# Warm-up operand, layer-1 norm broadcast in float32r, and separate first-level HGRN operand tiles, with their slot accounting

A Trainium2 kernel in Tile, reviewed for correctness before it was run.

## The reference

~~~python
import jax, jax.numpy as jnp
from jax import lax
import numpy as np
D_MODEL = 1024
BATCH = 1
SEQ = 256
DEPTH = 2
MEM_LEN = 256
GROUP_WIDTH = D_MODEL // 2
D_MIX = 3 * GROUP_WIDTH
MOBA_HEAD_DIM = 64
MOBA_HEADS = GROUP_WIDTH // MOBA_HEAD_DIM
MOBA_BLOCK = 256
MOBA_TOPK = 3
MOBA_Q_CHUNK = 16
HGRN_HEAD_DIM = 128
HGRN_HEADS = GROUP_WIDTH // HGRN_HEAD_DIM
HGRN_CHUNK = 64
MEM_HEAD_DIM = 128
MEM_HEADS = GROUP_WIDTH // MEM_HEAD_DIM
ROPE_THETA = 500000.0
ROPE_DIM = MOBA_HEAD_DIM // 4
NORM_EPS = 1e-6
IN_COLS = 3 * GROUP_WIDTH + 3 * GROUP_WIDTH + GROUP_WIDTH + D_MIX
kernel_name = "hymba_moba_hgrn2_memxattn_block"
def rms_norm(x, g):
    xf = x.astype(jnp.float32)
    y = xf * lax.rsqrt(jnp.mean(xf * xf, axis=-1, keepdims=True) + NORM_EPS)
    return (y * g.astype(jnp.float32)).astype(x.dtype)
def partial_rope(x, positions):
    half = ROPE_DIM // 2
    inv_freq = ROPE_THETA ** (-jnp.arange(half, dtype=jnp.float32) / half)
    ang = positions.astype(jnp.float32)[..., None] * inv_freq
    cos = jnp.cos(ang)[:, :, None, :]
    sin = jnp.sin(ang)[:, :, None, :]
    xr = x[..., :ROPE_DIM].astype(jnp.float32)
    x1, x2 = xr[..., :half], xr[..., half:]
    rot = jnp.concatenate([x1 * cos - x2 * sin, x2 * cos + x1 * sin], axis=-1).astype(x.dtype)
    return jnp.concatenate([rot, x[..., ROPE_DIM:]], axis=-1)
def moba_attention(q, k, v):
    B, S, H, D = q.shape
    BLK, QC = MOBA_BLOCK, MOBA_Q_CHUNK
    nb = -(-S // BLK)
    pad = nb * BLK - S
    topk = min(MOBA_TOPK, nb)
    kbh = jnp.pad(k, ((0, 0), (0, pad), (0, 0), (0, 0))).reshape(B, nb, BLK, H, D).transpose(0, 3, 1, 2, 4)
    vbh = jnp.pad(v, ((0, 0), (0, pad), (0, 0), (0, 0))).reshape(B, nb, BLK, H, D).transpose(0, 3, 1, 2, 4)
    kmean = jnp.mean(kbh.astype(jnp.float32), axis=3)
    scale = D ** -0.5
    nqc = S // QC
    qch = q.reshape(B, nqc, QC, H, D).transpose(1, 0, 3, 2, 4)
    bi = jnp.arange(B)[:, None, None, None]
    hi = jnp.arange(H)[None, :, None, None]
    blk_ids = jnp.arange(nb)
    def one_chunk(args):
        ci, qi = args
        start = ci * QC
        own = start // BLK
        qpos = start + jnp.arange(QC)
        gate = jnp.einsum('bhqd,bhnd->bhqn', qi.astype(jnp.float32), kmean)
        gate = jnp.where(blk_ids < own, gate, -jnp.inf)
        _, sel = lax.top_k(gate, topk)
        sel_ok = sel < own
        k_sel = kbh[bi, hi, sel]
        v_sel = vbh[bi, hi, sel]
        s_sel = jnp.einsum('bhqd,bhqkld->bhqkl', qi, k_sel).astype(jnp.float32) * scale
        s_sel = jnp.where(sel_ok[..., None], s_sel, -jnp.inf).reshape(B, H, QC, topk * BLK)
        k_own = lax.dynamic_index_in_dim(kbh, own, axis=2, keepdims=False)
        v_own = lax.dynamic_index_in_dim(vbh, own, axis=2, keepdims=False)
        kpos = own * BLK + jnp.arange(BLK)
        s_own = jnp.einsum('bhqd,bhld->bhql', qi, k_own).astype(jnp.float32) * scale
        s_own = jnp.where(kpos[None, :] <= qpos[:, None], s_own, -jnp.inf)
        p = jax.nn.softmax(jnp.concatenate([s_sel, s_own], axis=-1), axis=-1).astype(v.dtype)
        p_sel = p[..., :topk * BLK].reshape(B, H, QC, topk, BLK)
        p_own = p[..., topk * BLK:]
        return (jnp.einsum('bhqkl,bhqkld->bhqd', p_sel, v_sel)
                + jnp.einsum('bhql,bhld->bhqd', p_own, v_own))
    o = lax.map(one_chunk, (jnp.arange(nqc), qch))
    return o.transpose(1, 0, 3, 2, 4).reshape(B, S, H, D)
def hgrn2_chunkwise(q, f_logit, i, lb):
    B, S, H, DK = q.shape
    DV = i.shape[-1]
    C = HGRN_CHUNK
    NC = S // C
    fl = f_logit.astype(jnp.float32)
    qf = jax.nn.silu(q.astype(jnp.float32))
    log_f = jnp.logaddexp(jnp.log(lb), jnp.log1p(-lb) + jax.nn.log_sigmoid(fl))
    kf = (1.0 - lb) * jax.nn.sigmoid(-fl)
    vf = i.astype(jnp.float32)
    def to_chunks(t):
        return t.reshape(B, NC, C, H, t.shape[-1]).transpose(1, 0, 3, 2, 4)
    causal = jnp.tril(jnp.ones((C, C), dtype=bool))
    def step(state, inp):
        qc, lfc, kc, vc = inp
        A = jnp.cumsum(lfc, axis=2)
        diff = A[:, :, :, None, :] - A[:, :, None, :, :]
        decay = jnp.exp(jnp.where(causal[:, :, None], diff, -jnp.inf))
        scores = jnp.einsum('bhtd,bhtsd,bhsd->bhts', qc, decay, kc)
        o = (jnp.einsum('bhts,bhsv->bhtv', scores, vc)
             + jnp.einsum('bhtd,bhdv->bhtv', qc * jnp.exp(A), state))
        A_end = A[:, :, -1:, :]
        state = (jnp.exp(A_end[:, :, 0, :])[..., None] * state
                 + jnp.einsum('bhsd,bhsv->bhdv', kc * jnp.exp(A_end - A), vc))
        return state, o
    s0 = jnp.zeros((B, H, DK, DV), jnp.float32)
    _, o = lax.scan(step, s0, (to_chunks(qf), to_chunks(log_f), to_chunks(kf), to_chunks(vf)))
    return o.transpose(1, 0, 3, 2, 4).reshape(B, S, H, DV)
def memory_attention(q, k, v):
    scale = q.shape[-1] ** -0.5
    s = jnp.einsum('bshd,bmhd->bhsm', q, k).astype(jnp.float32) * scale
    p = jax.nn.softmax(s, axis=-1).astype(v.dtype)
    return jnp.einsum('bhsm,bmhd->bshd', p, v)
def setup_inputs(seed: int = 0) -> dict:
    key = jax.random.key(seed)
    ks = jax.random.split(key, 14)
    f32 = jnp.float32
    def gain(k, shape):
        return 1.0 + 0.02 * jax.random.normal(k, shape, f32)
    return {
        "x": jax.random.normal(ks[0], (BATCH, SEQ, D_MODEL), f32),
        "mem": jax.random.normal(ks[1], (BATCH, MEM_LEN, D_MODEL), f32),
        "positions": jnp.tile(jnp.arange(SEQ, dtype=jnp.int32)[None, :], (BATCH, 1)),
        "norm_g": gain(ks[2], (DEPTH, D_MODEL)),
        "w_in": jax.random.normal(ks[3], (DEPTH, D_MODEL, IN_COLS), f32) * D_MODEL ** -0.5,
        "w_out": jax.random.normal(ks[4], (DEPTH, D_MIX, D_MODEL), f32) * D_MIX ** -0.5,
        "moba_q_norm": gain(ks[5], (DEPTH, MOBA_HEAD_DIM)),
        "moba_k_norm": gain(ks[6], (DEPTH, MOBA_HEAD_DIM)),
        "hgrn_lb_logits": 0.5 * jax.random.normal(ks[7], (DEPTH, GROUP_WIDTH), f32),
        "hgrn_o_norm": gain(ks[8], (DEPTH, HGRN_HEAD_DIM)),
        "mem_norm_g": gain(ks[9], (DEPTH, D_MODEL)),
        "w_mem_kv": jax.random.normal(ks[10], (DEPTH, D_MODEL, 2 * GROUP_WIDTH), f32) * D_MODEL ** -0.5,
        "mem_q_norm": gain(ks[11], (DEPTH, MEM_HEAD_DIM)),
        "mem_k_norm": gain(ks[12], (DEPTH, MEM_HEAD_DIM)),
    }
def reference(x, mem, positions, norm_g, w_in, w_out, moba_q_norm, moba_k_norm, hgrn_lb_logits,
              hgrn_o_norm, mem_norm_g, w_mem_kv, mem_q_norm, mem_k_norm):
    B, S, _ = x.shape
    M = mem.shape[1]
    G = GROUP_WIDTH
    lb_all = jnp.cumsum(jax.nn.softmax(hgrn_lb_logits.astype(jnp.float32), axis=0), axis=0)
    lb_all = lb_all - lb_all[0:1]
    split_points = [G * n for n in range(1, 8)]
    for l in range(DEPTH):
        h = rms_norm(x, norm_g[l])
        proj = h @ w_in[l]
        q_a, k_a, v_a, q_h, f_h, i_h, q_m, z = jnp.split(proj, split_points, axis=-1)
        qa = partial_rope(rms_norm(q_a.reshape(B, S, MOBA_HEADS, MOBA_HEAD_DIM), moba_q_norm[l]), positions)
        ka = partial_rope(rms_norm(k_a.reshape(B, S, MOBA_HEADS, MOBA_HEAD_DIM), moba_k_norm[l]), positions)
        va = v_a.reshape(B, S, MOBA_HEADS, MOBA_HEAD_DIM)
        o_a = moba_attention(qa, ka, va).reshape(B, S, G)
        o_h = hgrn2_chunkwise(q_h.reshape(B, S, HGRN_HEADS, HGRN_HEAD_DIM),
                              f_h.reshape(B, S, HGRN_HEADS, HGRN_HEAD_DIM),
                              i_h.reshape(B, S, HGRN_HEADS, HGRN_HEAD_DIM),
                              lb_all[l].reshape(HGRN_HEADS, HGRN_HEAD_DIM))
        o_h = rms_norm(o_h, hgrn_o_norm[l]).astype(x.dtype).reshape(B, S, G)
        kv_m = rms_norm(mem, mem_norm_g[l]) @ w_mem_kv[l]
        k_m, v_m = jnp.split(kv_m, 2, axis=-1)
        km = rms_norm(k_m.reshape(B, M, MEM_HEADS, MEM_HEAD_DIM), mem_k_norm[l])
        vm = v_m.reshape(B, M, MEM_HEADS, MEM_HEAD_DIM)
        qm = rms_norm(q_m.reshape(B, S, MEM_HEADS, MEM_HEAD_DIM), mem_q_norm[l])
        o_m = memory_attention(qm, km, vm).reshape(B, S, G)
        y = jnp.concatenate([o_a, o_h, o_m], axis=-1) * jax.nn.silu(z)
        x = x + y @ w_out[l]
    return x
_drawn_inputs = setup_inputs
def setup_inputs(seed=0):
    import zlib
    import numpy as np
    out = dict(_drawn_inputs(seed))
    spreads = {}
    factors = {'norm_g': 3.959,
     'moba_q_norm': 8.0,
     'moba_k_norm': 8.0,
     'hgrn_lb_logits': 3.071,
     'hgrn_o_norm': 6.325,
     'mem_norm_g': 8.0,
     'mem_q_norm': 8.0,
     'mem_k_norm': 8.0}
    for name, (base, spread) in spreads.items():
        noise = np.random.default_rng([zlib.crc32(name.encode()), seed]).standard_normal(out[name].shape)
        drawn = base * np.exp(spread * noise) if base else spread * noise
        out[name] = __import__('jax').numpy.asarray(drawn.astype(out[name].dtype))
    for name, factor in factors.items():
        out[name] = (out[name] * factor).astype(out[name].dtype)
    return out
~~~

## The kernel before

This version passed the check below.

Parts that the change does not touch are left out, as marked.

~~~python
import math
from contextlib import ExitStack, nullcontext
from fractions import Fraction
import numpy as np
import concourse.bass as bass
import concourse.tile as tile
from concourse import mybir
from concourse._compat import with_exitstack
from concourse.masks import make_identity
F32 = mybir.dt.float32
F32R = mybir.dt.float32r
BF = mybir.dt.bfloat16
I32 = mybir.dt.int32
U8 = mybir.dt.uint8
AF = mybir.ActivationFunctionType
OP = mybir.AluOpType
AX = mybir.AxisListType
PS = bass.MemoryType.PSUM
D = 1024
S = 256
DEPTH = 2
G = 512
NCOL = 10 * G
DMIX = 3 * G
EPS = 1e-6
THETA = 500000.0
HALF = 8
NEG = -1e30
MAGIC = 1.5 * 2.0 ** 23
QA, KA, VA, QH, FH, IH, QM, ZA, ZH, ZM = range(10)
GR_MEM, GR_NORM, GR_LB, GR_O, GR_MQ, GR_MK = 0, 16, 32, 40, 42, 44
NG = 46
G0 = 48
A_, H_, M_ = 0, 1, 2
RAW_BUFS, WH_BUFS, WL_BUFS = 4, 4, 3
DMA_AHEAD, H_AHEAD, L_AHEAD = 5, 4, 2
WARM = 17
KT_ORDER = (4, 5, 6, 7, 0, 1, 2, 3, 8, 9, 10, 11)
@with_exitstack
def hymba_kernel(ctx: ExitStack, tc: tile.TileContext, front, x, x_t, mem, mem_t, positions, w_in, w_out, w_mem_kv,
                 moba_g, out):
    nc = tc.nc
    cst = ctx.enter_context(tc.tile_pool(name="cst", bufs=1))
    sb = ctx.enter_context(tc.tile_pool(name="sb", bufs=1))
    psum = ctx.enter_context(tc.tile_pool(name="psum", bufs=1, space=PS))
    def dram(t, off, ap):
        return bass.AP(tensor=t.tensor, offset=t.offset + off, ap=ap)
    def acc_tile():
        return psum.tile([128, 512], F32, name="acc", tag="acc", bufs=4)
    held = {"sd": 0, "P": 0, "PTh": 0, "PTl": 0}
    room_of = {"sd": 4, "P": 2, "PTh": 1, "PTl": 1}
    def room(what, n=1):
        while held[what] + n > room_of[what]:
            yield
    def take(*whats):
        for w in whats:
            yield from room(w)
        while any(held[w] >= room_of[w] for w in whats):
            yield
        for w in whats:
            held[w] += 1
    def side_tile():
        held["sd"] += 1
        assert held["sd"] <= 4
        return psum.tile([128, 512], F32, name="sd", tag="sd", bufs=4)
    def rel(what="sd", n=1):
        held[what] -= n
    def small(name, n):
        return sb.tile([128, n], F32, name=name, tag=name, bufs=2)
# ... lines 70 to 76 left out
    KV = 2 * G
# ... lines 78 to 81 left out
    for l in range(DEPTH):
# ... lines 83 to 85 left out
        for c in (KA, QA, IH, ZH, ZA, ZM, QM, VA):
            (add_a if c in (ZA, ZM) else add_b)(w_in, base + c * G * D)
        for kt in KT_ORDER:
            chunks.append(("A", dram(w_out, (l * DMIX + kt * 128) * D, [[D, 128], [1, D]]), None))
# ... lines 90 to 93 left out
    def pin(ins):
        tc.keep_in_program_order(ins)
    def load(dst, src):
        tc.keep_in_program_order(nc.sync.dma_start(dst, src))
    def dma_to(n):
        while st["dma"] < min(n, len(chunks)):
            i = st["dma"]
            ap = chunks[i][1]
            raws[i] = sb.tile([128, 1024], F32, name="wr", tag="wr", bufs=RAW_BUFS)
            load(raws[i], ap)
            st["dma"] += 1
    def parts(i):
        return (slice(0, 512), slice(512, 1024)) if i < 3 else (slice(0, 1024),)
    def h_to(n):
        while st["h"] < min(n, len(chunks)):
            i = st["h"]
            off = 16 if chunks[i][0] == "A" else 0
            whs[i] = sb.tile([128, 1088], F32R, name="wh", tag="wh", bufs=WH_BUFS)[:, off:off + 1024]
            g = chunks[i][2]
            if g is None:
                ins = nc.scalar.copy(whs[i], raws[i])
                if i == 12:
                    pin(ins)
            else:
                for sl in parts(i):
                    nc.scalar.activation(whs[i][:, sl], raws[i][:, sl], AF.Copy, scale=gT[:, g:g + 1])
            st["h"] += 1
    def l_to(n):
        while st["l"] < min(n, len(chunks)):
            i = st["l"]
            off = 16 if chunks[i][0] == "A" else 0
            wls[i] = sb.tile([128, 1088], F32R, name="wl", tag="wl", bufs=WL_BUFS)[:, off:off + 1024]
            g = chunks[i][2]
# ... lines 127 to 136 left out
    T = {}
# ... lines 138 to 153 left out
    def slot(first):
# ... lines 155 to 159 left out
        step()
    def mm(o, a, b, s, e):
        nc.tensor.matmul(o, lhsT=a, rhs=b, start=s, stop=e)
    def mm_row(o, a, b):
        tc.keep_in_program_order(nc.tensor.matmul(o, lhsT=a, rhs=b, start=True, stop=True))
    def group_b(th, tl):
        acc = [acc_tile() for _ in range(2)]
        for c in range(4):
            i = st["c"]
            for j in range(2):
# ... lines 170 to 179 left out
                if not (c == 3 and j == 1):
                    slot(j == 1)
        return acc
    def group_kv(th, tl, km, vm, home):
        while home is side_tile and held["sd"] > 2:
            step()
        acc = [[a() for _ in range(2)] for a in (home, acc_tile)]
        def part(c, g):
            i = c + c0
            wH, wL = whs[i][:, g * 512:(g + 1) * 512], wls[i][:, g * 512:(g + 1) * 512]
            for t in range(2):
                ts = slice(t * 128, (t + 1) * 128)
                mm(acc[g][t], th[:, c, ts], wH, c == 0, False)
                mm(acc[g][t], tl[:, c, ts], wH, False, False)
                mm(acc[g][t], th[:, c, ts], wL, False, c == 7)
        def fin():
            i = st["c"]
# ... lines 197 to 210 left out
        for c in (6, 7):
            part(c, 1)
            fin()
            if c == 7:
                spawn(vm(acc[1]))
            slot(True)
    def group_a(thl, each):
        for h in range(4):
# ... lines 219 to 222 left out
            for k in range(8):
                wH, wL = whs[i][:, k * 128:(k + 1) * 128], wls[i][:, k * 128:(k + 1) * 128]
                mm(o, wH, thl[:, k, 0], k == 0, False)
                mm(o, wH, thl[:, k, 1], False, False)
                mm(o, wL, thl[:, k, 0], False, k == 7)
                if k == 3:
                    slot(False)
            st["c"] += 1
            del whs[i], wls[i], raws[i]
            if h % 2:
                spawn(each(h - 1, acc))
            slot(True)
    g0 = cst.tile([128, G0 + 256], F32, name="gT")
    gT = g0[:, 0:NG]
    raws[0] = sb.tile([128, 1024], F32, name="wr", tag="wr", bufs=RAW_BUFS)
    mw = {i: sb.tile([128, 1280], F32, name=f"mw{i}", tag=t, bufs=1) for i, t in ((1, "k2"), (2, "y2"), (3, "hq0"))}
# ... lines 239 to 241 left out
    mraw = sb.tile([128, 4, 256], F32, name="mraw", tag="hq1", bufs=1)
    memr = [sb.tile([128, D], F32, name="memr", tag="P", bufs=2) for t in range(2)]
    held["P"] += 2
    xs = sb.tile([128, 8, S], F32, name="xs")
    zT = {br: sb.tile([128, 1024], F32, name=f"zT{br}") for br in (A_, M_)}
    xr = [zT[A_], zT[M_]]
    pos_i = cst.tile([128, 2], I32, name="pos_i")
    mg = sb.tile([128, 2, 2, 64], F32, name="mg", tag="hT1", bufs=1)
# ... lines 250 to 261 left out
        load(xs[:, 4 * h:4 * h + 4], dram(x_t, h * 128 * 1024, [[1024, 128], [1, 1024]]))
    dma_to(11)
    for t in range(2):
        load(memr[t], dram(mem, t * 128 * D, [[D, 128], [1, D]]))
    def g_loads():
        while "hT0" not in done:
            yield
        load(pos_i, dram(positions, 0, [[2, 128], [1, 2]]))
        load(mg, dram(moba_g, 0, [[0, 128], [1, 256]]))
    zb = cst.tile([128, 256], BF, name="zb")
    nc.vector.memset(zb, 0.0)
    dm = cst.tile([128, 1], F32, name="dm")
    nc.vector.memset(dm, 0.0)
    nc.scalar.activation(dm, dm, AF.Sin)
    pt = side_tile()
    for _ in range(WARM):
        mm(pt[:, :256], zb[:, :128], zb, True, True)
    rel()
    ident = cst.tile([128, 128], F32, name="ident")
    make_identity(nc, ident)
    pw = cst.tile([128, 16], F32, name="pw")
    nc.gpsimd.memset(pw, -0.5)
    invf = (np.float64(THETA) ** (-np.arange(HALF) / HALF)).astype(np.float32)
    fr = cst.tile([128, HALF], F32, name="fr")
    for j in range(HALF):
        nc.gpsimd.memset(fr[:, j:j + 1], float(invf[j]))
    si = cst.tile([128, 1], I32, name="si")
    nc.gpsimd.iota(si, pattern=[[1, 1]], base=0, channel_multiplier=1)
    mTh = sb.tile([128, 8, 256], F32R, name="mTh")
    mTl = sb.tile([128, 8, 256], F32R, name="mTl")
    def m_split(k0, k1):
        if k0 < 4:
            src = (mw[k0][:, 0:256] if k0 else g0[:, G0:])[:, None, :]
        else:
            src = mraw[:, k0 - 4:k1 - 4]
        nc.scalar.copy(mTh[:, k0:k1], src)
        nc.vector.tensor_tensor(mTl[:, k0:k1], src, mTh[:, k0:k1].bitcast(F32), op=OP.subtract)
    def g_msplit():
        for k in (2, 3, 4, 6):
# ... lines 301 to 309 left out
    rm = cst.tile([128, 2], F32, name="rm")
    rm2 = cst.tile([128, 2], F32, name="rm2")
    hT = sb.tile([128, 8, 2, 256], F32R, name="hT")
    hTh, hTl = hT[:, :, 0], hT[:, :, 1]
    def g_mem_r():
# ... lines 315 to 317 left out
        for t in range(2):
            tc.keep_in_program_order(nc.scalar.activation(memr[t], memr[t], AF.Square, accum_out=ss[:, t:t + 1]))
        rel("P", 2)
        ms = small("msm", 2)
        nc.vector.tensor_scalar(ms, ss, 1.0 / D, EPS, op0=OP.mult, op1=OP.add)
        nc.gpsimd.tensor_tensor(rm, ms, pw[:, :2], op=OP.pow)
        yield 2
        nc.vector.reciprocal(rm2, ms)
        nc.vector.tensor_scalar(rm2, rm2, 1.0 / 128, None, op0=OP.mult)
        nc.vector.scalar_tensor_tensor(gkq, in0=gT[:, GR_MQ:GR_MQ + 2], scalar=128.0 ** -0.5,
                                       in1=gT[:, GR_MK:GR_MK + 2], op0=OP.mult, op1=OP.mult)
        done.add("rm")
    def norm_tiles():
        yield from take("PTh", "PTl")
        T["xc"] = [sb.tile([128, 4, S], F32, name="xc", tag=t, bufs=1) for t in ("PTh", "PTl")]
    def norm_ones():
        ones = sb.tile([128, 128], F32, name="ones", tag="sq", bufs=2)
        nc.gpsimd.memset(ones, 1.0)
        return ones
    def norm_inputs(l, ss, ones):
        xc = T["xc"]
        ms = small("msx", 2)
        r = small("rx", 2)
        nc.vector.tensor_scalar(ms, ss, 1.0 / D, EPS, op0=OP.mult, op1=OP.add)
        nc.gpsimd.tensor_tensor(r, ms, pw[:, :2], op=OP.pow)
        yield
        dg = sb.tile([128, 2, 128], F32, name="dg", tag="sg", bufs=2)
        for t in range(2):
            nc.vector.tensor_scalar(dg[:, t], ident, r[:, t:t + 1], None, op0=OP.mult)
        if l:
            yield
        yield from room("sd")
        rb = side_tile()
        tc.keep_in_program_order(nc.tensor.matmul(rb[:, :S], lhsT=ones, rhs=dg.rearrange("p t s -> p (t s)"),
                                                  start=True, stop=True))
        yield
        for kp in range(5):
            if kp < 4:
                for k in (2 * kp, 2 * kp + 1):
                    c = GR_NORM + 8 * l + k
                    nc.vector.scalar_tensor_tensor(xc[k // 4][:, k % 4], in0=xs[:, k], scalar=gT[:, c:c + 1],
                                                   in1=rb[:, :S], op0=OP.mult, op1=OP.mult)
            if kp:
                ks, xp = slice(2 * kp - 2, 2 * kp), xc[kp // 3][:, (2 * kp - 2) % 4:(2 * kp - 2) % 4 + 2]
                nc.scalar.copy(hTh[:, ks], xp)
                nc.vector.tensor_tensor(hTl[:, ks], xp, hTh[:, ks].bitcast(F32), op=OP.subtract)
            yield
        rel()
        rel("PTh")
        rel("PTl")
        done.add(f"hT{l}")
    def g_norm0():
        sq = sb.tile([128, D], F32, name="sqx", tag="hF", bufs=1)
        ss = small("ssx", 2)
        for t in range(2):
            nc.scalar.activation(sq, xr[t], AF.Square, accum_out=ss[:, t:t + 1])
        ones = norm_ones()
        yield from norm_tiles()
        yield 2
        yield from norm_inputs(0, ss, ones)
    def g_norm(l):
        xc = T["xc"]
        ones = norm_ones()
        nc.gpsimd.tensor_tensor(xc[0][:, 0], xc[0][:, 0], xc[0][:, 1], op=OP.add)
        yield
        yield from room("sd")
        ss = side_tile()
        for t in range(2):
            tc.keep_in_program_order(nc.tensor.matmul(ss[:, t:t + 1], lhsT=xc[0][:, 0, t * 128:(t + 1) * 128],
                                                      rhs=ones[:, 0:1], start=True, stop=True))
        yield
        rel()
        yield from norm_inputs(l, ss[:, 0:2], ones)
    mk = cst.tile([128, 8, 32], U8, name="mk")
    hSd = cst.tile([128, 8, 32], F32, name="hSd")
    cm = cst.tile([128, 256], F32, name="cm")
    sc8 = cst.tile([128, 2, 2, HALF], F32, name="sc8")
    rtA = cst.tile([128, 2, 2, 2, 64], F32, name="rtA")
    rtB = cst.tile([128, 2, 2, 2, 16], F32, name="rtB")
    gkq = cst.tile([128, 2], F32, name="gkq")
    hST = sb.tile([128, 4, 2, 128], F32, name="hST")
    def g_setup():
# ... lines 400 to 409 left out
        rt = sb.tile([128, 8, 2 * HALF], F32, name="rt", tag="hT4", bufs=1)
        ang = rt[:, 0].rearrange("p (a b) -> p a b", a=2)
        nc.vector.tensor_tensor(ang, pf[:, :, None].to_broadcast([128, 2, HALF]),
                                fr[:, None, :].to_broadcast([128, 2, HALF]), op=OP.mult)
        kf = rt[:, 1:4]
        sn = rt[:, 5].rearrange("p (a b) -> p a b", a=2)
        a2 = rt[:, 6:8].rearrange("p q (a b) -> p q a b", a=2)
        an = rt[:, 0]
        def periods(j, shift, off):
            nc.vector.tensor_scalar(kf[:, j], an, 0.5 / math.pi / 2.0 ** shift, off, op0=OP.mult, op1=OP.add)
            nc.vector.tensor_scalar(kf[:, j], kf[:, j], MAGIC, None, op0=OP.add)
            nc.vector.tensor_scalar(kf[:, j], kf[:, j], MAGIC, None, op0=OP.subtract)
        def take(j, shift, *which, dst=an):
            src = an
            for i in which:
                nc.vector.scalar_tensor_tensor(dst, in0=kf[:, j], scalar=-two_pi[i] * 2.0 ** shift, in1=src,
                                               op0=OP.mult, op1=OP.add)
                src = dst
        periods(0, 22, 0.0)
        take(0, 22, 0, 1)
        yield
        periods(1, 11, 0.0)
        take(1, 11, 0, 1)
        take(0, 22, 2)
        yield
        periods(2, 0, 0.0)
        take(2, 0, 0, 1)
        yield
        take(1, 11, 2, 3)
        take(2, 0, 2)
        take(0, 22, 3)
        yield
        for q in range(2):
            periods(q, 0, 0.25 * q)
            take(q, 0, 0, 1, 2, dst=rt[:, 6 + q])
            yield
        nc.vector.tensor_scalar(a2[:, 1], a2[:, 1], math.pi / 2, None, op0=OP.add)
# ... lines 447 to 450 left out
        for l in range(DEPTH):
            for q in range(2):
                g = mg[:, q, l]
                A = rtA[:, l, q]
                B = rtB[:, l, q]
                def gb(a, n):
                    return g[:, None, a:a + n].to_broadcast([128, 2, n])
                nc.gpsimd.tensor_tensor(A[:, :, 0:8], sc8[:, 1], gb(0, 8), op=OP.mult)
                nc.gpsimd.tensor_tensor(A[:, :, 8:16], sc8[:, 1], gb(8, 8), op=OP.mult)
# ... lines 460 to 465 left out
        nc.gpsimd.affine_select(cm[:, 128:], cm[:, 128:], pattern=[[-1, 128]], compare_op=OP.is_ge, fill=NEG,
                                base=0, channel_multiplier=1)
        nc.gpsimd.memset(hSd, 0.0)
        sp = small("sp", 1)
        nc.vector.tensor_scalar(sp.bitcast(I32), si, 31, None, op0=OP.bitwise_and)
        ti = sb.tile([128, 32], I32, name="ti", tag="sg", bufs=2)
        nc.gpsimd.iota(ti, pattern=[[1, 32]], base=0, channel_multiplier=0)
        xi = sb.tile([128, 32], I32, name="xi", tag="sg", bufs=2)
        xf = sb.tile([128, 32], F32, name="xf", tag="sq", bufs=2)
        ge = sb.tile([128, 32], F32, name="ge", tag="sq", bufs=2)
        nc.vector.tensor_tensor(xi, ti, sp.bitcast(I32).to_broadcast([128, 32]), op=OP.bitwise_xor)
        nc.gpsimd.tensor_copy(xf, xi)
        nc.vector.tensor_tensor(xi, ti, sp.bitcast(I32).to_broadcast([128, 32]), op=OP.subtract)
# ... lines 479 to 485 left out
        lo = sb.tile([128, 4], F32, name="lo", tag="sg", bufs=2)
# ... lines 487 to 494 left out
    zh = sb.tile([128, 2, 512], F32, name="zh")
    def heads(t, n):
        return t.rearrange("p (h d) -> p h d", h=n)
    def sumsq(dst, acc, n):
        sq = sb.tile([128, 512], F32, name="sq", tag="sq", bufs=2)
        nc.scalar.activation(sq, acc, AF.Square)
        nc.vector.tensor_reduce(dst, heads(sq, n), AX.X, OP.add)
    def rsq(name, ss, n, width):
        ms = small(name + "m", n)
        nc.vector.tensor_scalar(ms, ss, 1.0 / width, EPS, op0=OP.mult, op1=OP.add)
        r = small(name + "r", n)
        nc.gpsimd.tensor_tensor(r, ms, pw[:, :n], op=OP.pow)
        return r
    def g_km(l, acc):
        ss = small("ssk", 8)
        kn = sb.tile([128, 2, 512], F32, name="kn", tag="qk", bufs=1)
        nc.vector.tensor_copy(kn[:, 0], acc[0])
        nc.scalar.copy(kn[:, 1], acc[1])
        if True:
            rel("sd", 2)
        yield
        for t in range(2):
# ... lines 517 to 529 left out
        for t in range(2):
            nc.vector.tensor_tensor(heads(kn[:, t], 4), heads(kn[:, t], 4),
                                    r[:, t * 4:t * 4 + 4][:, :, None].to_broadcast([128, 4, 128]), op=OP.mult)
        yield 3
        kmh = sb.tile([128, 4, 256], F32R, name="kmh", tag="kmh", bufs=1)
        kml = sb.tile([128, 4, 256], F32R, name="kml", tag="kml", bufs=1)
        g = gkq[:, l:l + 1]
        for t in range(2):
            ts = slice(t * 128, (t + 1) * 128)
            yield from room("sd")
            pt = side_tile()
            for h in range(4):
                nc.tensor.transpose(pt[:, h * 128:(h + 1) * 128], kn[:, t, h * 128:(h + 1) * 128], ident)
            nc.scalar.activation(kmh[:, :, ts], heads(pt, 4), AF.Copy, scale=g)
            nc.vector.scalar_tensor_tensor(kml[:, :, ts], in0=heads(pt, 4), scalar=g, in1=kmh[:, :, ts].bitcast(F32),
                                           op0=OP.mult, op1=OP.subtract)
            rel()
        T["km"] = kmh, kml
        done.add(f"km{l}")
    def g_vm(l, acc):
        vmh = sb.tile([128, 2, 512], F32R, name="vmh", tag="vmh", bufs=1)
        vml = sb.tile([128, 2, 512], F32R, name="vml", tag="vml", bufs=1)
        while "rm" not in done:
            yield
        for t in range(2):
            nc.scalar.activation(vmh[:, t], acc[t], AF.Copy, scale=rm[:, t:t + 1])
            nc.vector.scalar_tensor_tensor(vml[:, t], in0=acc[t], scalar=rm[:, t:t + 1], in1=vmh[:, t].bitcast(F32),
                                           op0=OP.mult, op1=OP.subtract)
        T["vm"] = vmh, vml
        yield
    lbs = cst.tile([128, 2, 4], F32, name="lbs")
    def g_lb():
# ... lines 562 to 565 left out
        for q in range(2):
            nc.vector.tensor_tensor(d[:, q * 4:q * 4 + 4], lg[:, q * 4:q * 4 + 4], mx, op=OP.subtract)
        e = small("lbe", 8)
        tc.keep_in_program_order(nc.scalar.activation(e, d, AF.Exp))
        yield
        sm = small("lbs_", 4)
# ... lines 572 to 576 left out
            nc.vector.tensor_tensor(p[:, q * 4:q * 4 + 4], e[:, q * 4:q * 4 + 4], ri, op=OP.mult)
        c = small("lbc", 4)
        nc.vector.tensor_tensor(c, p[:, 0:4], p[:, 4:8], op=OP.add)
        nc.vector.tensor_tensor(lbs[:, 0], c, p[:, 0:4], op=OP.subtract)
        nc.vector.tensor_scalar(lbs[:, 1], lbs[:, 0], -1.0, 1.0, op0=OP.mult, op1=OP.add)
    def g_f(l, h0, acc):
        cs = slice(h0 * 256, h0 * 256 + 512)
        if h0 == 0:
            T["F"] = sb.tile([128, 1024], F32, name="hF", tag="hF", bufs=1)
            T["K"] = sb.tile([128, 1024], F32, name="hK", tag="hq1", bufs=1)
        f, k = T["F"], T["K"]
        for o, sign in ((f, 1.0), (k, -1.0)):
            ins = nc.scalar.activation(o[:, cs], acc, AF.Sigmoid, scale=sign)
            if l == 0 and h0 == 0:
                pin(ins)
        yield
        if l > 0:
            for h in (h0, h0 + 1):
                hs = slice(h * 256, h * 256 + 256)
                nc.vector.tensor_scalar(f[:, hs], f[:, hs], lbs[:, 1, h:h + 1], lbs[:, 0, h:h + 1],
                                        op0=OP.mult, op1=OP.add)
                nc.vector.tensor_scalar(k[:, hs], k[:, hs], lbs[:, 1, h:h + 1], None, op0=OP.mult)
    def g_q(l, h0, acc):
        cs = slice(h0 * 256, h0 * 256 + 512)
        if h0 == 0:
            T["Q"] = sb.tile([128, 32, 64], F32, name="hQ", tag="hq0", bufs=1)
        sg = sb.tile([128, 512], F32, name="sg", tag="sg", bufs=2)
        nc.scalar.activation(sg, acc, AF.Sigmoid)
        yield
        nc.vector.tensor_tensor(T["Q"][:, h0 * 8:h0 * 8 + 16, 0:32], heads(acc, 16), heads(sg, 16), op=OP.mult)
        if h0 == 2:
            spawn(g_hgrn(l))
    def g_ih(l, acc):
        T["ih"] = sb.tile([128, 2, 512], F32, name="ih", tag="ih", bufs=1)
        for t in range(2):
            nc.scalar.copy(T["ih"][:, t], acc[t])
        yield 2
        done.add(f"ih{l}")
    def g_va(l, acc):
        T["va"] = sb.tile([128, 2, 512], F32, name="va", tag="hq1", bufs=1)
        for t in range(2):
            nc.scalar.copy(T["va"][:, t], acc[t])
        yield 2
        done.add(f"va{l}")
    def g_zh(l, acc):
        for t in range(2):
            sg = sb.tile([128, 512], F32, name="sg", tag="sg", bufs=2)
            nc.scalar.activation(sg, acc[t], AF.Sigmoid)
            yield
            nc.vector.tensor_tensor(zh[:, t], acc[t], sg, op=OP.mult)
        done.add(f"z{H_}{l}")
    def g_zt(l, br, h0, acc):
        sg = sb.tile([128, 512], F32, name="sg", tag="sg", bufs=2)
        nc.scalar.activation(sg, acc, AF.Sigmoid)
        yield
        nc.vector.tensor_tensor(zT[br][:, h0 * 256:h0 * 256 + 512], acc, sg, op=OP.mult)
        if h0 == 2:
            done.add(f"z{br}{l}")
    def y_tile(c, br, off=0):
        if br == A_:
            t = sb.tile([128, 1088], F32R, name=f"y{c}{br}", tag=f"y{c}{br}", bufs=1)
            return t[:, 48 - off:1072 - off].rearrange("p (k s) -> p k s", k=4)
        return sb.tile([128, 4, 256], F32R, name=f"y{c}{br}", tag=f"y{c}{br}", bufs=1)
    def y_tiles(br):
        if f"y{br}" not in T:
            if br == M_:
                y2 = sb.tile([128, 2, 4, 256], F32R, name="y2", tag="y2", bufs=1)
                T[f"y{br}"] = [y2[:, c] for c in range(2)]
            else:
                T[f"y{br}"] = [y_tile(c, br) for c in "hl"]
        return T[f"y{br}"]
    def y_store(l, br, u, po):
        yh, yl = (a.rearrange("p k s -> p (k s)")[:, u * 512:(u + 1) * 512] for a in y_tiles(br))
        ys = sb.tile([128, 512], F32, name="ys", tag="sq", bufs=2)
        nc.vector.tensor_tensor(ys, po, zT[br][:, u * 512:(u + 1) * 512], op=OP.mult)
        nc.scalar.copy(yh, ys)
        nc.vector.tensor_tensor(yl, ys, yh.bitcast(F32), op=OP.subtract)
        rel()
        for k in (2 * u, 2 * u + 1):
            done.add(f"y{4 * br + k}_{l}")
    def y_transpose(l, t, gain):
        yield from room("sd")
        pt = side_tile()
        for j in range(4):
            nc.tensor.transpose(pt[:, j * 128:(j + 1) * 128], zh[:, t, j * 128:(j + 1) * 128], ident)
        p3 = heads(pt, 4)
        oh, ol = (a[:, :, t * 128:(t + 1) * 128] for a in y_tiles(H_))
        nc.scalar.activation(oh, p3, AF.Copy, scale=gain)
        nc.vector.scalar_tensor_tensor(ol, in0=p3, scalar=gain, in1=oh.bitcast(F32), op0=OP.mult, op1=OP.subtract)
        rel()
        yield
        if t == 1:
            for k in range(4):
                done.add(f"y{4 * H_ + k}_{l}")
    def g_hgrn(l):
        QX, K, F = T["Q"], T["K"], T["F"]
        T.pop(f"y{H_}", None)
        Q, Q1 = QX[:, :, 0:32], QX[:, :, 32:48]
        K4 = K.rearrange("p (h s) -> p h s", h=4)
        St = hST.rearrange("p h t s -> p (h t) s")
        def odd(a, m):
            return a.rearrange("p a (n two m) -> p a n two m", two=2, m=m)[:, :, :, 1]
        def even(a, m):
            return a.rearrange("p a (n two m) -> p a n two m", two=2, m=m)[:, :, :, 0]
        def put(j, d, g, view=lambda a: a):
            mj, d = view(mk[:, j][:, None, :]), view(d)
            nc.vector.copy_predicated(d, mj.to_broadcast([128] + list(d.shape)[1:]), g)
        def mul(o, a, t):
            nc.vector.tensor_tensor(o, a, t[..., None].to_broadcast(list(o.shape)), op=OP.mult)
        def row(view):
            g = side_tile()
            for i in range(8):
                for j in range(4):
                    c = i * 4 + j
                    mm_row(g[j * 32:j * 32 + 32, i * 48:i * 48 + 48], K[:, c * 32:c * 32 + 32], view(QX[:, c]))
            return g, g[:, 0:8 * 48].rearrange("p (a s) -> p a s", s=48)
        Tm = F
        def up(m):
            nonlocal Tm
            Kv = K.rearrange("p (n two m) -> p n two m", two=2, m=m)
            Tv = Tm.rearrange("p (n two) -> p n two", two=2)
            mul(Kv[:, :, 0], Kv[:, :, 0], Tv[:, :, 1])
            if m < 64:
                T2 = sb.tile([128, 512 // m], F32, name=f"hT{m}", tag=f"hT{m}", bufs=1)
                nc.vector.tensor_tensor(T2, Tv[:, :, 0], Tv[:, :, 1], op=OP.mult)
                Tm = T2
        yield
        F3 = F.rearrange("p (b s) -> p b s", s=32)
        Q1v = Q1.rearrange("p b (n m) -> p b n m", m=1)
        nc.vector.tensor_tensor(Q1v, odd(Q, 1), odd(F3, 1), op=OP.mult)
        yield 2
        yield from room("sd")
        g, gs = row(lambda a: a[:, 0:48])
        yield 2
        nc.vector.tensor_tensor(even(Q, 1), even(Q, 1), even(F3, 1), op=OP.mult)
        nc.vector.tensor_tensor(odd(Q, 1), Q1v, even(F3, 1), op=OP.mult)
        up(1)
        put(0, hSd, gs[:, :, 0:32])
        put(1, hSd, gs[:, :, 32:48].rearrange("p a (n m) -> p a n m", m=1), lambda a: odd(a, 1))
        rel()
        for m in (2, 8):
            n = 8 // m
            yield
            def quad(a):
                return a.rearrange("p a (n u v s) -> p a n u v s", u=2, v=2, s=m)
            Qv = quad(Q)
            Tq = Tm.rearrange("p (b n u v) -> p b n u v", b=32, u=2, v=2)
            X = QX[:, :, 32:64].rearrange("p b (n x s) -> p b n x s", x=4, s=m)
            B, C = X[:, :, :, 1], X[:, :, :, 2:4]
            mul(B, Qv[:, :, :, 1, 1], Tq[:, :, :, 1, 0])
            mul(C[:, :, :, 0], Qv[:, :, :, 1, 0], Tq[:, :, :, 0, 1])
            mul(C[:, :, :, 1], B, Tq[:, :, :, 0, 1])
            yield 2
            yield from room("sd")
            g, gs = row(lambda a: a.rearrange("p (n x) -> p n x", x=4 * m)[:, :, m:])
            yield 2
            mul(Qv[:, :, :, 0, 1], Qv[:, :, :, 0, 1], Tq[:, :, :, 0, 0])
            for v in range(2):
                mul(Qv[:, :, :, 1, v], C[:, :, :, v], Tq[:, :, :, 0, 0])
            up(m)
            up(2 * m)
            j = m.bit_length()
            put(j, hSd, gs[:, :, 0:24].rearrange("p a (n x) -> p a n x", x=3 * m),
                lambda a: a.rearrange("p a (n x) -> p a n x", x=4 * m)[:, :, :, m:])
            gx = gs[:, :, 24:48].rearrange("p a (n x s) -> p a n x s", x=3, s=m)
            put(j + 1, hSd, gx[:, :, :, 0], lambda a: quad(a)[:, :, :, 1, 1])
            for v in range(2):
                put(6 + m // 8, hSd, gx[:, :, :, 1 + v], lambda a, v=v: quad(a)[:, :, :, 1, v])
            rel()
        for q in range(0, 128, 32):
            nc.scalar.copy(St[q:q + 32, :, q:q + 32], hSd[q:q + 32])
        for m in (32, 64):
            yield 3 if m == 32 else 2
            yield from room("sd")
            g = side_tile()
            for a in range(0, 8, 2):
                for q in range(0, 128, 2 * m):
                    for b in range(2):
                        c = (a + b) * 128 + q
                        mm_row(g[q + b * m:q + b * m + m, a // 2 * m:(a // 2 + 1) * m],
                               K[:, c:c + m], Q[:, (c + m) // 32:(c + 2 * m) // 32])
            yield 2
            n = 512 // m
            Tv = Tm.rearrange("p (n two) -> p n two", two=2)
            Qh = Q.rearrange("p (n two a) s -> p n two a s", two=2, a=m // 32)[:, :, 1]
            nc.vector.tensor_tensor(Qh, Qh, Tv[:, :, 0:1][:, :, :, None].to_broadcast([128, n, m // 32, 32]),
                                    op=OP.mult)
            up(m)
            S2 = hST.rearrange("p h t s -> p (h t) s").rearrange("p (a b) s -> p a b s", b=2)
            for q in range(0, 128, 2 * m):
                for b in range(2):
                    nc.scalar.copy(S2[q:q + m, :, b, q + m:q + 2 * m],
                                   g[q + b * m:q + b * m + m, 0:4 * m].rearrange("p (a s) -> p a s", s=m))
            rel()
        yield 7
        yield from room("sd")
        g = side_tile()
        for h in range(4):
            mm(g[:, h * 128:(h + 1) * 128], K4[:, h, 0:128], Q[:, h * 8 + 4:h * 8 + 8], True, True)
        xc = K[:, 0:512]
        nc.scalar.copy(xc, g)
        rel()
        yield 2
        while f"ih{l}" not in done:
# ... lines 781 to 784 left out
        for t in range(2):
            yield from room("sd")
            o = side_tile()
            for h in range(4):
                hs = slice(h * 128, (h + 1) * 128)
                mm(o[:, hs], hST[:, h, t], ih[:, t, hs], True, t == 0)
                if t == 1:
                    mm(o[:, hs], xc[:, hs], ih[:, 0, hs], False, True)
            po.append(o)
            sumsq(ss[:, t * 4:t * 4 + 4], o, 4)
# ... lines 795 to 799 left out
        for t in range(2):
            for h in range(4):
                z = zh[:, t, h * 128:(h + 1) * 128]
                nc.vector.scalar_tensor_tensor(z, in0=po[t][:, h * 128:(h + 1) * 128],
                                               scalar=r[:, t * 4 + h:t * 4 + h + 1], in1=z,
                                               op0=OP.mult, op1=OP.mult)
            rel()
            yield
        yield 2
        for t in range(2):
            yield from y_transpose(l, t, gT[:, GR_O + l:GR_O + l + 1])
    def g_qk(l, q, acc):
        ss = small("ssa", 16)
        ms = small("msa", 16)
        r = small("rka" if q else "rqa", 16)
        if q or l:
            kr = sb.tile([128, 2, 512], F32, name="kr", tag="qk", bufs=1)
        else:
            yield from room("P")
            held["P"] += 1
            kr = sb.tile([128, 4, 384], F32, name="P", tag="P", bufs=2)
            kr = kr.rearrange("p h s -> p (h s)")[:, 0:1024].rearrange("p (t s) -> p t s", t=2)
        for t in range(2):
# ... lines 823 to 827 left out
            k3 = heads(kr[:, t], 8)
            nc.vector.tensor_tensor(k3, a3, rtA[:, l, q, t][:, None, :].to_broadcast([128, 8, 64]), op=OP.mult)
            tm = sb.tile([128, 8, 16], F32, name="tm", tag="tm", bufs=2)
            nc.vector.tensor_tensor(tm[:, :, 0:8], a3[:, :, 8:16],
                                    rtB[:, l, q, t][:, None, 0:8].to_broadcast([128, 8, 8]), op=OP.mult)
            nc.vector.tensor_tensor(tm[:, :, 8:16], a3[:, :, 0:8],
                                    rtB[:, l, q, t][:, None, 8:16].to_broadcast([128, 8, 8]), op=OP.mult)
            yield
            nc.vector.tensor_tensor(k3[:, :, 0:16], k3[:, :, 0:16], tm, op=OP.add)
# ... lines 837 to 852 left out
        if q:
            k2 = [sb.tile([128, 4, 2, 256], F32R, name="k2", tag=t, bufs=1) for t in ("k2", "y2")]
# ... lines 855 to 881 left out
    def g_moba_unit(l, u):
# ... lines 883 to 886 left out
        P = sb.tile([128, 4, 384], F32, name="P", tag="P", bufs=2)
# ... lines 888 to 940 left out
        PT = sb.tile([128, 4, 384], F32, name="PT", tag=tag, bufs=1)
# ... lines 942 to 958 left out
        PT = [T.pop(f"PT{e}") for e in range(2)]
# ... lines 960 to 980 left out
    def g_qm(l, acc):
        ss = small("ssq", 8)
        qm = sb.tile([128, 2, 512], F32, name="qm", tag="qk", bufs=1)
# ... lines 984 to 991 left out
        qmh = sb.tile([128, 4, 256], F32R, name="qmh", tag="ih", bufs=1)
        qml = sb.tile([128, 4, 256], F32R, name="qml", tag="hF", bufs=1)
# ... lines 994 to 1007 left out
    def g_mem_unit(l, u, qm, r, nr):
# ... lines 1009 to 1012 left out
        P = sb.tile([128, 2, 2, 256], F32, name="P", tag="P", bufs=2)
# ... lines 1014 to 1045 left out
        PT = [sb.tile([128, 2, 2, 256], F32R, name=n, tag=n, bufs=1) for n in ("PTh", "PTl")]
# ... lines 1047 to 1072 left out
    def w_out_phase(l):
# ... lines 1074 to 1105 left out
        sent = [0]
        def put(b, t0, t1):
            (nc.scalar if sent[0] % 2 else nc.sync).dma_start(
                dram(out, b * 128 * S + t0, [[S, 128], [1, t1 - t0]]), xs[:, b, t0:t1])
# ... lines 1110 to 1170 left out
def kernel(**inputs):
# ... lines 1172 to 1207 left out
    for name, a in laid.items():
        a = np.ascontiguousarray(a)
        arrays[f"in_{name}_dram"] = a
        args.append(nc.dram_tensor(f"in_{name}_dram", a.shape, mybir.dt.from_np(a.dtype), kind="ExternalInput").ap())
    args.append(nc.dram_tensor("out_0_dram", (1, D, S), F32, kind="ExternalOutput").ap())
# ... lines 1213 to 1217 left out
~~~

## The change

The change shortens the front and the critical path of the HGRN stage. PE warm-up reads a built-in constant of ones, so no memset stands before it. In layer 1 the inverse-norm row is split into a high and a low part and broadcast by two float32r matmuls in place of one float32 matmul. The raw HGRN `K` and query go into the idle `PTl` and `PTh` slots, so the first decay level can be applied out of place, and the level-0/1 score matmuls are issued later, together with those of level 2.

~~~diff
--- before.py
+++ after.py
@@ -33,9 +33,9 @@
 G0 = 48
 A_, H_, M_ = 0, 1, 2
 RAW_BUFS, WH_BUFS, WL_BUFS = 4, 4, 3
 DMA_AHEAD, H_AHEAD, L_AHEAD = 5, 4, 2
-WARM = 17
+WARM = 18
 KT_ORDER = (4, 5, 6, 7, 0, 1, 2, 3, 8, 9, 10, 11)
 @with_exitstack
 def hymba_kernel(ctx: ExitStack, tc: tile.TileContext, front, x, x_t, mem, mem_t, positions, w_in, w_out, w_mem_kv,
                  moba_g, out):
@@ -267,16 +267,15 @@
         while "hT0" not in done:
             yield
         load(pos_i, dram(positions, 0, [[2, 128], [1, 2]]))
         load(mg, dram(moba_g, 0, [[0, 128], [1, 256]]))
-    zb = cst.tile([128, 256], BF, name="zb")
-    nc.vector.memset(zb, 0.0)
     dm = cst.tile([128, 1], F32, name="dm")
     nc.vector.memset(dm, 0.0)
     nc.scalar.activation(dm, dm, AF.Sin)
+    one = nc.const_aps.tensor(1.0, [128, 256], BF)
     pt = side_tile()
     for _ in range(WARM):
-        mm(pt[:, :256], zb[:, :128], zb, True, True)
+        mm(pt[:, :256], one[:, :128], one, True, True)
     rel()
     ident = cst.tile([128, 128], F32, name="ident")
     make_identity(nc, ident)
     pw = cst.tile([128, 16], F32, name="pw")
@@ -330,27 +329,39 @@
     def norm_tiles():
         yield from take("PTh", "PTl")
         T["xc"] = [sb.tile([128, 4, S], F32, name="xc", tag=t, bufs=1) for t in ("PTh", "PTl")]
     def norm_ones():
-        ones = sb.tile([128, 128], F32, name="ones", tag="sq", bufs=2)
-        nc.gpsimd.memset(ones, 1.0)
+        ones = sb.tile([128, 128], F32R, name="ones", tag="sq", bufs=2)
+        nc.gpsimd.memset(ones.bitcast(F32), 1.0)
         return ones
     def norm_inputs(l, ss, ones):
         xc = T["xc"]
         ms = small("msx", 2)
         r = small("rx", 2)
         nc.vector.tensor_scalar(ms, ss, 1.0 / D, EPS, op0=OP.mult, op1=OP.add)
         nc.gpsimd.tensor_tensor(r, ms, pw[:, :2], op=OP.pow)
         yield
-        dg = sb.tile([128, 2, 128], F32, name="dg", tag="sg", bufs=2)
-        for t in range(2):
-            nc.vector.tensor_scalar(dg[:, t], ident, r[:, t:t + 1], None, op0=OP.mult)
         if l:
-            yield
+            dg = sb.tile([128, 2, 2, 128], F32R, name="dg", tag="sg", bufs=2)
+            rh = small("rh", 2)
+            rl = small("rl", 2)
+            nc.vector.tensor_scalar(rh.bitcast(I32), r.bitcast(I32), -4096, None, op0=OP.bitwise_and)
+            nc.vector.tensor_tensor(rl, r, rh, op=OP.subtract)
+            for a, eng, d in ((rh, nc.vector, dg[:, 0]), (rl, nc.gpsimd, dg[:, 1])):
+                eng.tensor_tensor(d, ident[:, None, :].to_broadcast([128, 2, 128]),
+                                  a[:, :, None].to_broadcast([128, 2, 128]), op=OP.mult)
+            dgs = [dg[:, c].rearrange("p t s -> p (t s)") for c in range(2)]
+            yield
+        else:
+            dg = sb.tile([128, 2, 128], F32, name="dg", tag="sg", bufs=2)
+            for t in range(2):
+                nc.vector.tensor_scalar(dg[:, t], ident, r[:, t:t + 1], None, op0=OP.mult)
+            dgs = [dg.rearrange("p t s -> p (t s)")]
         yield from room("sd")
         rb = side_tile()
-        tc.keep_in_program_order(nc.tensor.matmul(rb[:, :S], lhsT=ones, rhs=dg.rearrange("p t s -> p (t s)"),
-                                                  start=True, stop=True))
+        for c, d in enumerate(dgs):
+            tc.keep_in_program_order(nc.tensor.matmul(rb[:, :S], lhsT=ones if l else ones.bitcast(F32), rhs=d,
+                                                      start=c == 0, stop=c == len(dgs) - 1))
         yield
         for kp in range(5):
             if kp < 4:
                 for k in (2 * kp, 2 * kp + 1):
@@ -383,9 +394,9 @@
         yield from room("sd")
         ss = side_tile()
         for t in range(2):
             tc.keep_in_program_order(nc.tensor.matmul(ss[:, t:t + 1], lhsT=xc[0][:, 0, t * 128:(t + 1) * 128],
-                                                      rhs=ones[:, 0:1], start=True, stop=True))
+                                                      rhs=ones[:, 0:1].bitcast(F32), start=True, stop=True))
         yield
         rel()
         yield from norm_inputs(l, ss[:, 0:2], ones)
     mk = cst.tile([128, 8, 32], U8, name="mk")
@@ -582,9 +593,10 @@
     def g_f(l, h0, acc):
         cs = slice(h0 * 256, h0 * 256 + 512)
         if h0 == 0:
             T["F"] = sb.tile([128, 1024], F32, name="hF", tag="hF", bufs=1)
-            T["K"] = sb.tile([128, 1024], F32, name="hK", tag="hq1", bufs=1)
+            yield from take("PTl")
+            T["K"] = sb.tile([128, 1024], F32, name="hK0", tag="PTl", bufs=1)
         f, k = T["F"], T["K"]
         for o, sign in ((f, 1.0), (k, -1.0)):
             ins = nc.scalar.activation(o[:, cs], acc, AF.Sigmoid, scale=sign)
             if l == 0 and h0 == 0:
@@ -598,9 +610,10 @@
                 nc.vector.tensor_scalar(k[:, hs], k[:, hs], lbs[:, 1, h:h + 1], None, op0=OP.mult)
     def g_q(l, h0, acc):
         cs = slice(h0 * 256, h0 * 256 + 512)
         if h0 == 0:
-            T["Q"] = sb.tile([128, 32, 64], F32, name="hQ", tag="hq0", bufs=1)
+            yield from take("PTh")
+            T["Q"] = sb.tile([128, 32, 48], F32, name="hQ0", tag="PTh", bufs=1)
         sg = sb.tile([128, 512], F32, name="sg", tag="sg", bufs=2)
         nc.scalar.activation(sg, acc, AF.Sigmoid)
         yield
         nc.vector.tensor_tensor(T["Q"][:, h0 * 8:h0 * 8 + 16, 0:32], heads(acc, 16), heads(sg, 16), op=OP.mult)
@@ -668,11 +681,13 @@
         if t == 1:
             for k in range(4):
                 done.add(f"y{4 * H_ + k}_{l}")
     def g_hgrn(l):
-        QX, K, F = T["Q"], T["K"], T["F"]
+        QX0, K0, F = T["Q"], T["K"], T["F"]
         T.pop(f"y{H_}", None)
-        Q, Q1 = QX[:, :, 0:32], QX[:, :, 32:48]
+        QX = sb.tile([128, 32, 64], F32, name="hQ", tag="hq0", bufs=1)
+        K = sb.tile([128, 1024], F32, name="hK", tag="hq1", bufs=1)
+        Q0, Q1, Q = QX0[:, :, 0:32], QX0[:, :, 32:48], QX[:, :, 0:32]
         K4 = K.rearrange("p (h s) -> p h s", h=4)
         St = hST.rearrange("p h t s -> p (h t) s")
         def odd(a, m):
             return a.rearrange("p a (n two m) -> p a n two m", two=2, m=m)[:, :, :, 1]
@@ -682,55 +697,60 @@
             mj, d = view(mk[:, j][:, None, :]), view(d)
             nc.vector.copy_predicated(d, mj.to_broadcast([128] + list(d.shape)[1:]), g)
         def mul(o, a, t):
             nc.vector.tensor_tensor(o, a, t[..., None].to_broadcast(list(o.shape)), op=OP.mult)
-        def row(view):
+        def row(K, view):
             g = side_tile()
             for i in range(8):
                 for j in range(4):
                     c = i * 4 + j
-                    mm_row(g[j * 32:j * 32 + 32, i * 48:i * 48 + 48], K[:, c * 32:c * 32 + 32], view(QX[:, c]))
+                    mm_row(g[j * 32:j * 32 + 32, i * 48:i * 48 + 48], K[:, c * 32:c * 32 + 32], view(c))
             return g, g[:, 0:8 * 48].rearrange("p (a s) -> p a s", s=48)
         Tm = F
-        def up(m):
+        def pairs(a, m):
+            return a.rearrange("p (n two m) -> p n two m", two=2, m=m)
+        def up(m, src=K):
             nonlocal Tm
-            Kv = K.rearrange("p (n two m) -> p n two m", two=2, m=m)
             Tv = Tm.rearrange("p (n two) -> p n two", two=2)
-            mul(Kv[:, :, 0], Kv[:, :, 0], Tv[:, :, 1])
+            mul(pairs(K, m)[:, :, 0], pairs(src, m)[:, :, 0], Tv[:, :, 1])
             if m < 64:
                 T2 = sb.tile([128, 512 // m], F32, name=f"hT{m}", tag=f"hT{m}", bufs=1)
                 nc.vector.tensor_tensor(T2, Tv[:, :, 0], Tv[:, :, 1], op=OP.mult)
                 Tm = T2
+        def quad(a, m):
+            return a.rearrange("p a (n u v s) -> p a n u v s", u=2, v=2, s=m)
+        def put_low(gs):
+            put(0, hSd, gs[:, :, 0:32])
+            put(1, hSd, gs[:, :, 32:48].rearrange("p a (n m) -> p a n m", m=1), lambda a: odd(a, 1))
         yield
         F3 = F.rearrange("p (b s) -> p b s", s=32)
         Q1v = Q1.rearrange("p b (n m) -> p b n m", m=1)
-        nc.vector.tensor_tensor(Q1v, odd(Q, 1), odd(F3, 1), op=OP.mult)
-        yield 2
-        yield from room("sd")
-        g, gs = row(lambda a: a[:, 0:48])
-        yield 2
-        nc.vector.tensor_tensor(even(Q, 1), even(Q, 1), even(F3, 1), op=OP.mult)
+        nc.scalar.copy(pairs(K, 1)[:, :, 1], pairs(K0, 1)[:, :, 1])
+        nc.vector.tensor_tensor(Q1v, odd(Q0, 1), odd(F3, 1), op=OP.mult)
+        nc.vector.tensor_tensor(even(Q, 1), even(Q0, 1), even(F3, 1), op=OP.mult)
         nc.vector.tensor_tensor(odd(Q, 1), Q1v, even(F3, 1), op=OP.mult)
-        up(1)
-        put(0, hSd, gs[:, :, 0:32])
-        put(1, hSd, gs[:, :, 32:48].rearrange("p a (n m) -> p a n m", m=1), lambda a: odd(a, 1))
-        rel()
+        up(1, K0)
         for m in (2, 8):
             n = 8 // m
             yield
-            def quad(a):
-                return a.rearrange("p a (n u v s) -> p a n u v s", u=2, v=2, s=m)
-            Qv = quad(Q)
+            Qv = quad(Q, m)
             Tq = Tm.rearrange("p (b n u v) -> p b n u v", b=32, u=2, v=2)
             X = QX[:, :, 32:64].rearrange("p b (n x s) -> p b n x s", x=4, s=m)
             B, C = X[:, :, :, 1], X[:, :, :, 2:4]
             mul(B, Qv[:, :, :, 1, 1], Tq[:, :, :, 1, 0])
             mul(C[:, :, :, 0], Qv[:, :, :, 1, 0], Tq[:, :, :, 0, 1])
             mul(C[:, :, :, 1], B, Tq[:, :, :, 0, 1])
             yield 2
-            yield from room("sd")
-            g, gs = row(lambda a: a.rearrange("p (n x) -> p n x", x=4 * m)[:, :, m:])
+            yield from room("sd", 2 if m == 2 else 1)
+            g, gs = row(K, lambda c: QX[:, c].rearrange("p (n x) -> p n x", x=4 * m)[:, :, m:])
+            if m == 2:
+                low = row(K0, lambda c: QX0[:, c])[1]
             yield 2
+            if m == 2:
+                rel("PTh")
+                rel("PTl")
+                put_low(low)
+                rel()
             mul(Qv[:, :, :, 0, 1], Qv[:, :, :, 0, 1], Tq[:, :, :, 0, 0])
             for v in range(2):
                 mul(Qv[:, :, :, 1, v], C[:, :, :, v], Tq[:, :, :, 0, 0])
             up(m)
@@ -738,16 +758,16 @@
             j = m.bit_length()
             put(j, hSd, gs[:, :, 0:24].rearrange("p a (n x) -> p a n x", x=3 * m),
                 lambda a: a.rearrange("p a (n x) -> p a n x", x=4 * m)[:, :, :, m:])
             gx = gs[:, :, 24:48].rearrange("p a (n x s) -> p a n x s", x=3, s=m)
-            put(j + 1, hSd, gx[:, :, :, 0], lambda a: quad(a)[:, :, :, 1, 1])
+            put(j + 1, hSd, gx[:, :, :, 0], lambda a: quad(a, m)[:, :, :, 1, 1])
             for v in range(2):
-                put(6 + m // 8, hSd, gx[:, :, :, 1 + v], lambda a, v=v: quad(a)[:, :, :, 1, v])
+                put(6 + m // 8, hSd, gx[:, :, :, 1 + v], lambda a, v=v: quad(a, m)[:, :, :, 1, v])
             rel()
         for q in range(0, 128, 32):
             nc.scalar.copy(St[q:q + 32, :, q:q + 32], hSd[q:q + 32])
         for m in (32, 64):
-            yield 3 if m == 32 else 2
+            yield 7 if m == 32 else 2
             yield from room("sd")
             g = side_tile()
             for a in range(0, 8, 2):
                 for q in range(0, 128, 2 * m):
~~~

## The check

The check is the build for the chip, then a run in the instruction-level simulator with its race detector on. The run must end, and the outputs must be finite and agree with the reference within bounds. The ways it can end:

A. it passes
B. a data race: two accesses to the same memory (SBUF, PSUM or DRAM) that nothing orders, a PSUM bank conflict among them
C. a semaphore race: a wait that different increments can meet, or an increment or clear that is not ordered with a wait and can change what the wait sees
D. deadlock or hang: instructions wait on each other for ever, whether the build finds the cycle, the simulator stops, or the run times out
E. NaN or inf turns up in an output or on the way
F. wrong values: finite, but they differ from the reference by more than the check allows
G. a read of memory that was never written or still holds another tile's data, or an access out of bounds
H. the build refuses the kernel: no space, an operand or instruction that the hardware rules do not allow, or a check of the builder such as low-precision accumulation
I. the chip stops the program with an error

## The review, before the run

**PTh/PTl slots (most new traffic).** `g_f` runs `yield from take("PTl")` and `g_q` runs `take("PTh")`, once per layer at `h0 == 0`. `g_hgrn` calls `rel("PTh")` and `rel("PTl")` once per layer, in the `m == 2` trip, so the counts balance.
- The previous holder is `xc`. It is released in `norm_inputs` just before `done.add(f"hT{l}")`, and the F group's matmuls need `hT`. The take should therefore pass at once, and `g_f(l, 2)` cannot pick up a stale `T["K"]`.
- The last accesses to `K0` and `QX0` are the matmuls of `low = row(K0, ...)`, traced before the `yield 2` and the release. Later PT tiles are therefore traced after them.
- Sizes: `hQ0` is 32·48 = 1536 floats, equal to the `[128, 4, 384]` PT tile. `hK0` is 1024.

**Cycles.** While `g_hgrn` holds both PT slots it waits only on `room("sd", 2)`. A memory or MoBA unit could wait for PT, but those need QM, or KA and QA, which come well after this trip. `group_kv` at home in `sd` holds two of four, leaving two. The `hq0`/`hq1` tiles are first written at the start of `g_hgrn`, before `va`, as in the old order. The pinned layer-0 sigmoid now waits on `xc`, which the F matmuls already imply.

**PSUM sd.** After `room("sd", 2)` both `row` calls run with no yield, so the assert of 4 holds. There is one `rel()` after `put_low` and one at the end of the trip. The m=8 trip takes one and releases one.

**HGRN algebra.**
- `K` odd comes from the ACT copy, and `K` even from `up(1, K0)`, so all 1024 columns are written before `row(K, ...)`.
- `Q` even is `Q0·F_even`, and `Q` odd is `Q1·F_even`, as before.
- `K0` and `Q0` are never overwritten, so `low` sees the same operands that the early row saw.
- `QX` columns 32:64 are no longer partly filled by Q1. `row` reads `[:, :, m:]` of each group of 4m, and `B` and `C` write exactly those, so no unwritten byte is read.
- `put_low` still comes before the m=2 puts into `hSd`. The `quad(a, m)` callers are all updated.
- The yields removed (2+2) equal those added (3 to 7), so later stages keep their place.

**Interleaved writers.** ACT writes the odd columns of `K` and DVE the even ones. The bytes are disjoint, and the tile dependencies cover the matmul readers.

**Norm broadcast.** The mask -4096 clears 12 mantissa bits of `r`, so `rh` keeps 12 significant bits. `rl` is the exact remainder, at most 12 bits. Each output column sums one nonzero term per matmul, so the error is near fp32 level. Start and stop are `c == 0` and `c == 1`, both into `rb[:, :S]`. `dg` is 512 floats, equal to the `sg` tile. Layer 0 bitcasts `ones` back to F32, so its operand dtypes match, and so does the `ones[:, 0:1].bitcast(F32)` use in `g_norm`.

**Warm-up.** `one` is a constant with a zero step along the free dim. Its results are never read, and nothing in the kernel writes it. All visible uses of `zb` are gone.

**SBUF.** The new `rh` and `rl` tags are tiny, and `zb` gave back 512 bytes per partition.

**Least trust.** `nc.gpsimd.memset(ones.bitcast(F32), 1.0)` writes as float32 what a float32r matmul then reads through `lhsT=ones`. The value 1.0 is exact, so the numbers are safe. A builder rule that float32r operands be produced as float32r would refuse it. The visible float32r operands are mostly written in that dtype, so no visible line closes this. The GpSimd write of float32r into `dg[:, 1]`, the negative integer immediate and the bf16 constant lookup are smaller doubts of the same kind.

Chances: A 0.71, B 0.03, C 0.01, D 0.07, E 0.01, F 0.04, G 0.02, H 0.10, I 0.01.

Forecast: A

## The result

The version passed the check. It also gave the right result on a Trainium2 chip.

## Which parts matter

Each of these was run through the same check:

- the change without its part at lines 387 to 602 (from `rhs=ones[:, 0:1], start=True, stop=True))`) of the kernel before: was refused by the build ("AssertionError: matmul output free dimension mismatch: expected 64 (rhs free dimension), but got 48 /   line 143, in step: e[0] = next(e[1]) or 1 /   line 744, in g_hgrn: low = row(K0, lambda c: QX0[:, c])[1]")

## Why

The pass and the one ablation speak mainly to the HGRN operand move. The other explanations come from the code.

**Width of `hQ0`.** The delayed score matmuls use `low = row(K0, lambda c: QX0[:, c])[1]`, with no column slice, and write `g[..., i * 48:i * 48 + 48]`. That fits only because `g_q` now allocates `[128, 32, 48]`: 32 columns of Q0 and 16 of Q1. The old code took the slice itself with `a[:, 0:48]`. The run without the allocation part kept 64 columns, and the build refused it at that very line with "expected 64 (rhs free dimension), but got 48". The unsliced view therefore depends on the new allocation.

**Separate storage.** `up(1, K0)` reads `K0` and writes `K`, and `even(Q, 1)` is made from `even(Q0, 1)`. The raw operands stay intact until `row(K0, ...)`, although that call now follows the first decay level. Doing the level in place, as before, while delaying the row would give the low scores decayed operands and wrong values (not run).

The new tiles use `hq0` and `hq1`, and the raw ones `PTh` and `PTl`. Had the raw tiles stayed in `hq0` and `hq1` with `bufs=1`, the first write of `K` would come first in code and need the slot of `K0`. The last reader of `K0`, the low row, comes later, and `mm_row` keeps it in program order behind the row that reads `K`. That cycle was not reached, because the ablation stopped on the shape.

**Slot counts.** `yield from take("PTl")` and `yield from take("PTh")` run once per layer, at `h0 == 0`. `rel("PTh")` and `rel("PTl")` run once per layer, in the `m == 2` trip, after both rows have been traced. A release placed before the low row could let a later PT tile be traced ahead of the row's reads (not run).

For PSUM, `room("sd", 2 if m == 2 else 1)` covers two `row` calls with no yield between them. One `rel()` follows `put_low(low)` and one ends the trip. Asking room for one only could break the assert of four when three tiles are held (not run).

**Complete writes.** The ACT copy fills the odd columns of `K`, and `up(1, K0)` fills the even ones, before `row(K, ...)`. In `QX`, columns 32:64 are read from offset m in each group of 4m, and `B` and `C` write exactly those. Without the ACT copy, half of `K` would be read unwritten (not run).

**Norm row.** In layer 1 the two matmuls use `start=c == 0` and `stop=c == len(dgs) - 1`. The Trainium skill's PSUM page says a first-flag matmul overwrites what it addresses, so a start on both would leave only the `rl` part. The mask -4096 leaves 12 significant bits in `rh`, `rl` is the exact remainder, and the ones are exact. The pass shows the result is within bounds.

**float32r production.** The builder accepted `nc.gpsimd.memset(ones.bitcast(F32), 1.0)` ahead of a float32r matmul. It also accepted the GpSimd write into `dg[:, 1]`.

**Not settled.** No run isolates the norm split, the warm-up constant or the count 18. The ablation also dropped `rhs=ones[:, 0:1].bitcast(F32)`, but the reported error lies elsewhere. Whether mixing float32 and float32r operands there would be refused is open. How many bits float32r keeps is nowhere stated.

## On a chip

A simulator pass leaves open whether the chip's float32r products keep both halves of the norm split closely enough; the code relies on this, and nothing shown states the format's width. The result reports a right answer on a Trainium2 chip, which covers the tested inputs; it gives no timing, so whether the change is faster is not shown.

## The review in hindsight

The forecast of A was right. The step that decided it was following the raw operands: "`K0` and `Q0` are never overwritten, so `low` sees the same operands that the early row saw", together with the once-per-layer count of takes and releases and the two-tile room check. The doubt it trusted least, the float32 memset feeding a float32r matmul, was fairly weighed, and the pass closed it.

Three points were thinner than they looked. The review treated the 48 columns of `hQ0` only as a slot size ("32·48 = 1536 floats, equal to the `[128, 4, 384]` PT tile"). The more important use is that `QX0[:, c]` must be exactly 48 wide to match the matmul output, and the ablation shows the build refusing 64. Setting `i * 48 + 48` beside `lambda c: QX0[:, c]` would have closed it.

It stated that the warm-up constant has "a zero step along the free dim", which no line shows. It also called the norm error "near fp32 level" without a stated float32r width. Neither affected the forecast.

## What to carry to other kernels

When a change moves an operand into its own tile and drops a slice at the consumer, check the new tile's inner width against the matmul's output width; the ablation shows the build refusing a mismatch of 64 against 48. When one matmul becomes a sum of two, check that only the first carries the start flag, since the skill's PSUM page says a first-flag matmul overwrites what it addresses.
